# A change to a kernel

A Trainium2 kernel in Tile for eight cores. Each change is traced through the code before it is run; then its result is given, and at the end why.

## The inputs

From the reference program:

~~~python
D_MODEL = 1024
BATCH = 1
SEQ = 256
DEPTH = 1
MIX_WIDTH = D_MODEL
HEAD_DIM = 64
RWKV_WIDTH = MIX_WIDTH // 2
RWKV_HEADS = RWKV_WIDTH // HEAD_DIM
MOBA_WIDTH = MIX_WIDTH - RWKV_WIDTH
MOBA_HEADS = MOBA_WIDTH // HEAD_DIM
DECAY_LORA = 64
ICLR_LORA = 64
GATE_LORA = 128
DECAY_SCALE = math.exp(-0.5)
GN_EPS = 64e-5
MOBA_BLOCK = 256
MOBA_TOPK = 3
MOBA_Q_CHUNK = 32
MEM_LEN = 256
XATTN_HEADS = 4
XATTN_HEAD_DIM = D_MODEL // XATTN_HEADS
D_FF = 4 * D_MODEL
NORM_EPS = 1e-6
RWKV_IN = 3 * RWKV_WIDTH + DECAY_LORA + ICLR_LORA + GATE_LORA
MOBA_IN = 3 * MOBA_WIDTH
IN_WIDTH = RWKV_IN + MOBA_IN
kernel_name = "hymba_rwkv7_moba_xattn_sqrelu"
_drawn_inputs = setup_float32
def setup_float32(seed: int = 0) -> dict:
    key = jax.random.key(0)
    ks = jax.random.split(key, 26)
    L = DEPTH
    f32 = jnp.float32
    nrm = lambda k, shape, s: jax.random.normal(k, shape, f32) * s
    return {
        "x": nrm(ks[0], (BATCH, SEQ, D_MODEL), 1.0),
        "mem": nrm(ks[1], (BATCH, MEM_LEN, D_MODEL), 1.0),
        "norm_mix": 1.0 + nrm(ks[2], (L, D_MODEL), 0.02),
        "w_in": nrm(ks[3], (L, D_MODEL, IN_WIDTH), D_MODEL ** -0.5),
        "rwkv_mu": jax.random.uniform(ks[4], (L, RWKV_IN), f32),
        "rwkv_w0": jax.random.uniform(ks[5], (L, RWKV_WIDTH), f32, -3.0, 1.0),
        "rwkv_w_up": nrm(ks[6], (L, DECAY_LORA, RWKV_WIDTH), 0.1 * DECAY_LORA ** -0.5),
        "rwkv_a0": nrm(ks[7], (L, RWKV_WIDTH), 0.1),
        "rwkv_a_up": nrm(ks[8], (L, ICLR_LORA, RWKV_WIDTH), 0.1 * ICLR_LORA ** -0.5),
        "rwkv_g_up": nrm(ks[9], (L, GATE_LORA, RWKV_WIDTH), GATE_LORA ** -0.5),
        "rwkv_k_k": 0.85 + nrm(ks[10], (L, RWKV_WIDTH), 0.02),
        "rwkv_k_a": 1.0 + nrm(ks[11], (L, RWKV_WIDTH), 0.02),
        "rwkv_r_k": nrm(ks[12], (L, RWKV_HEADS, HEAD_DIM), 0.1),
        "rwkv_ln_w": 1.0 + nrm(ks[13], (L, RWKV_WIDTH), 0.02),
        "rwkv_ln_b": nrm(ks[14], (L, RWKV_WIDTH), 0.01),
        "w_mix_out": nrm(ks[15], (L, MIX_WIDTH, D_MODEL), MIX_WIDTH ** -0.5),
        "norm_xattn": 1.0 + nrm(ks[16], (L, D_MODEL), 0.02),
        "norm_mem": 1.0 + nrm(ks[17], (L, D_MODEL), 0.02),
        "w_xq": nrm(ks[18], (L, D_MODEL, D_MODEL), D_MODEL ** -0.5),
        "w_xkv": nrm(ks[19], (L, D_MODEL, 2 * D_MODEL), D_MODEL ** -0.5),
        "w_xo": nrm(ks[20], (L, D_MODEL, D_MODEL), D_MODEL ** -0.5),
        "norm_ffn": 1.0 + nrm(ks[21], (L, D_MODEL), 0.02),
        "w_ff1": nrm(ks[22], (L, D_MODEL, D_FF), D_MODEL ** -0.5),
        "w_ff2": nrm(ks[23], (L, D_FF, D_MODEL), D_FF ** -0.5),
        "norm_final": 1.0 + nrm(ks[24], (D_MODEL,), 0.02),
    }
def setup_float32(seed=0):
    import zlib
    import numpy as np
    out = dict(_drawn_inputs(seed))
    spreads = {}
    factors = {'norm_mix': 3.729,
     'rwkv_w_up': 8.0,
     'rwkv_a0': 3.055,
     'rwkv_a_up': 3.557,
     'rwkv_k_k': 200.0,
     'rwkv_k_a': 6.699,
     'rwkv_ln_w': 49.143,
     'rwkv_ln_b': 172.425,
     'norm_xattn': 8.0,
     'norm_mem': 8.0,
     'norm_ffn': 16.98,
     'norm_final': 23.547}
    for name, (base, spread) in spreads.items():
        noise = np.random.default_rng([zlib.crc32(name.encode()), seed]).standard_normal(out[name].shape)
        drawn = base * np.exp(spread * noise) if base else spread * noise
        out[name] = __import__('jax').numpy.asarray(drawn.astype(out[name].dtype))
    for name, factor in factors.items():
        out[name] = (out[name] * factor).astype(out[name].dtype)
    return out
def setup_inputs():
    return {k: jnp.asarray(v).astype(jnp.bfloat16) for k, v in setup_float32(0).items()}
~~~

## The kernel

This version passes the check below.

~~~python
import contextlib
import math
import numpy as np
import ml_dtypes
from concourse import mybir, bass
BF = mybir.dt.bfloat16
F32 = mybir.dt.float32
ACT = mybir.ActivationFunctionType
ALU = mybir.AluOpType
AX = mybir.AxisListType
GROUPS = [list(range(8))]
EPS = 1e-6
GN_EPS = 64e-5
SDEC = 0.5 * math.exp(-0.5)
def input_shard_spec():
    a = ("core_a", "core_b", "hbm")
    return {
        "rwkv_w0": (None, a),
        "rwkv_w_up": (None, None, a),
        "rwkv_a0": (None, a),
        "rwkv_a_up": (None, None, a),
        "rwkv_g_up": (None, None, a),
        "rwkv_k_k": (None, a),
        "rwkv_k_a": (None, a),
        "rwkv_r_k": (None, a, None),
        "rwkv_ln_w": (None, a),
        "rwkv_ln_b": (None, a),
        "w_xq": (None, None, ("core_a", "core_b")),
        "w_xo": (None, ("core_a", "core_b"), None),
        "w_ff1": (None, None, a),
        "w_ff2": (None, a, None),
    }
def _consts():
    i = np.arange(128)
    eye = np.eye(128, dtype=np.float32)
    up = (i[:, None] < i[None, :]).astype(np.float32)
    upi = (i[:, None] <= i[None, :]).astype(np.float32)
    def blk(n):
        return (i[:, None] // n == i[None, :] // n).astype(np.float32)
    def lev(l):
        return up * (blk(2 ** l) - blk(2 ** (l - 1)))
    obd = blk(64)
    late = [obd, 0.5 * lev(1), 0.5 * up.T, 0.5 * upi, up, upi] + [lev(l) + eye for l in range(2, 8)]
    late = np.concatenate(late, axis=1)
    t = i % 32
    g = (t[:, None] == t[None, :]).astype(np.float32)
    caus = np.where(i[None, :] <= i[:, None], 0.0, -1e30).astype(np.float32)
    r = np.arange(8)
    sel = (r[None, None, :] == 4 * r[None, :2, None] + (i // 32)[:, None, None]).astype(np.float32).reshape(128, 16)
    f = np.concatenate([g, caus, eye - obd / 64, sel], axis=1)
    bf = ml_dtypes.bfloat16
    return eye.astype(bf), eye, late.astype(bf), f
def kernel(tc, ins, outs):
    nc = tc.nc
    pid = nc.sync.partition_id()
    eye_np, eyef_np, late_np, f_np = _consts()
    c_eye = nc.inline_tensor(eye_np, name="ceye")
    c_eyef = nc.inline_tensor(eyef_np, name="ceyef")
    c_late = nc.inline_tensor(late_np, name="clate")
    c_f = nc.inline_tensor(f_np, name="cfp")
    with tc.sbuf_pool(name="sb", bufs=1) as sb, tc.psum_pool(name="psp", bufs=4) as pp, \
            tc.psum_pool(name="psq", bufs=2) as pq_, tc.psum_pool(name="psm", bufs=2) as pm_:
        def S(shape, dt, name):
            return sb.tile(shape, dt, name=name)
        def PS(name, dt=F32):
            return pp.tile([128, 512 if dt == F32 else 1024], dt, name=name, tag="ps")
        def PX(name, dt=F32):
            return pq_.tile([128, 512 if dt == F32 else 1024], dt, name=name, tag="px")
        def PM(name, dt=F32):
            return pm_.tile([128, 512 if dt == F32 else 1024], dt, name=name, tag="pm")
        mm = nc.tensor.matmul
        TT = nc.vector.tensor_tensor
        TS = nc.vector.tensor_scalar
        STT = nc.vector.scalar_tensor_tensor
        act = nc.scalar.activation
        w_in = ins["w_in"]
        mu = ins["rwkv_mu"]
        hd = pid // 2
        xt = S([128, 2, 1024], BF, "xt")
        ident = S([128, 128], BF, "ident")
        identf = S([128, 128], F32, "identf")
        nmix = S([8, 128], BF, "nmix")
        prow = S([9, 128], BF, "prow")
        prow2 = S([4, 128], BF, "prow2")
        wl = S([128, 8, 256], BF, "wl")
        wh = {}
        def load_head(nm, base):
            wh[nm] = S([128, 8, 64], BF, "w_" + nm)
            nc.sync.dma_start(
                out=wh[nm][:],
                in_=w_in[0, :, bass.ds(pid * 64 + base, 64)].rearrange("(k p) n -> p k n", p=128))
        nc.sync.dma_start(out=xt[:, 0, :], in_=ins["x"][0, 0:128, :])
        nc.sync.dma_start(out=xt[:, 1, :], in_=ins["x"][0, 128:256, :])
        nc.scalar.dma_start(out=ident[:], in_=c_eye[:, :])
        nc.scalar.dma_start(out=nmix[:], in_=ins["norm_mix"][0].rearrange("(k p) -> k p", p=128))
        nc.scalar.dma_start(out=identf[:], in_=c_eyef[:, :])
        nc.sync.dma_start(
            out=prow[0:3, 0:64],
            in_=mu[0, 0:1536].rearrange("(a b) -> a b", b=512)[:, bass.ds(pid * 64, 64)])
        load_head("k", 512)
        nc.sync.dma_start(out=prow[3:5, 0:64], in_=mu[0, 1536:1664].rearrange("(a b) -> a b", b=64))
        nc.sync.dma_start(out=wl[:], in_=w_in[0, :, 1536:1792].rearrange("(k p) n -> p k n", p=128))
        load_head("r", 0)
        warm = S([128, 256], BF, "warm")
        nc.vector.memset(warm[:], 0.0)
        wupbd = S([128, 128], BF, "wupbd")
        aupbd = S([128, 128], BF, "aupbd")
        gup = S([128, 64], BF, "gup")
        nmem = S([8, 128], BF, "nmem")
        for i, n in enumerate(("rwkv_w0", "rwkv_a0", "rwkv_k_k", "rwkv_k_a")):
            nc.gpsimd.dma_start(out=prow[5 + i:6 + i, 0:64], in_=ins[n][0:1, :])
        nc.vector.memset(wupbd[:], 0.0)
        nc.vector.memset(aupbd[:], 0.0)
        nc.gpsimd.dma_start(out=wupbd[0:64, 0:64], in_=ins["rwkv_w_up"][0])
        nc.gpsimd.dma_start(out=aupbd[0:64, 0:64], in_=ins["rwkv_a_up"][0])
        nhalf = S([128, 2], F32, "nhalf")
        nc.vector.memset(nhalf[:], -0.5)
        uT = S([128, 8, 257], BF, "uT")
        nc.vector.memset(uT[:, :, 0:1], 0.0)
        ones = S([128, 128], F32, "ones")
        nc.vector.memset(ones[:], 1.0)
        cs = S([128, 129], F32, "cs")
        nc.vector.memset(cs[:, 0:1], 0.0)
        rsf = S([128, 257], F32, "rsf")
        nc.vector.memset(rsf[:, 0:1], 0.0)
        rscp = S([128, 129], F32, "rscp")
        nc.vector.memset(rscp[0:64, 0:1], 0.0)
        late = S([128, 12, 128], BF, "late")
        lsrc = c_late[:, :].rearrange("p (a b) -> p a b", b=128)
        nc.sync.dma_start(out=late[:, 0:1, :], in_=lsrc[:, 0:1, :])
        nc.sync.dma_start(out=prow2[3:4, :], in_=mu[0:1, 1664:1792])
        nc.sync.dma_start(out=gup[:], in_=ins["rwkv_g_up"][0])
        nc.sync.dma_start(out=prow2[0:1, 0:64], in_=ins["rwkv_r_k"][0])
        for i, n in enumerate(("rwkv_ln_w", "rwkv_ln_b")):
            nc.sync.dma_start(out=prow2[1 + i:2 + i, 0:64], in_=ins[n][0:1, :])
        nc.sync.dma_start(out=nmem[:], in_=ins["norm_mem"][0].rearrange("(k p) -> k p", p=128))
        wmqk = S([128, 8, 2, 64], BF, "wmqk")
        wmv = S([128, 8, 64], BF, "wmv")
        for i in range(2):
            nc.sync.dma_start(
                out=wmqk[:, :, i, :],
                in_=w_in[0, :, bass.ds(pid * 64 + 1792 + 512 * i, 64)].rearrange("(k p) n -> p k n", p=128))
        load_head("v", 1024)
        nc.sync.dma_start(out=late[:, 1:6, :], in_=lsrc[:, 1:6, :])
        cf = S([128, 400], F32, "cf")
        nc.sync.dma_start(out=cf[:], in_=c_f[:, :])
        nc.sync.dma_start(out=late[:, 6:12, :], in_=lsrc[:, 6:12, :])
        nc.sync.dma_start(
            out=wmv[:], in_=w_in[0, :, bass.ds(pid * 64 + 2816, 64)].rearrange("(k p) n -> p k n", p=128))
        gmat, caus, cbd = cf[:, 0:128], cf[:, 128:256], cf[:, 256:384]
        sel = cf[:, 384:400].rearrange("p (a r) -> p a r", r=8)
        obd, m_z1, m_lo, m_rb = late[:, 0, :], late[:, 1, :], late[:, 2, :], late[:, 3, :]
        m_k = late[:, 4:6, :]
        memt = S([128, 2, 1024], BF, "memt")
        nc.sync.dma_start(out=memt[:], in_=ins["mem"][0].rearrange("(b p) n -> p b n", p=128))
        wxk = S([128, 8, 256], BF, "wxk")
        wxv = S([128, 8, 256], BF, "wxv")
        wxo = S([128, 2, 4, 128], BF, "wxo")
        def load_kv(i, w):
            return nc.sync.dma_start(
                out=w[:],
                in_=ins["w_xkv"][0, :, bass.ds(hd * 256 + 1024 * i, 256)].rearrange("(k p) n -> p k n", p=128))
        def load_xo(d):
            return nc.sync.dma_start(
                out=wxo[:, d],
                in_=ins["w_xo"][0, 128 * d:128 * d + 128, :].rearrange("p (j b c) -> p j (b c)", j=4, b=2)[
                    :, :, bass.ds((pid % 2) * 128, 128)])
        load_kv(0, wxk)
        load_kv(1, wxv)
        for d in range(2):
            load_xo(d)
        wmix = S([128, 8, 1024], BF, "wmix")
        for i in range(2):
            nc.sync.dma_start(
                out=wmix[64 * i:64 * i + 64, :, :],
                in_=ins["w_mix_out"][0, 512 * i:512 * i + 512, :].rearrange("(r p) n -> p r n", p=64))
        wxq = S([128, 8, 256], BF, "wxq")
        nc.sync.dma_start(out=wxq[:], in_=ins["w_xq"][0].rearrange("(k p) n -> p k n", p=128))
        xres = S([128, 256], BF, "xres")
        for j in range(4):
            nc.sync.dma_start(
                out=xres[32 * j:32 * j + 32, :], in_=ins["x"][0, bass.ds(pid * 32, 32), 256 * j:256 * j + 256])
        gains = {}
        def load_gain(n):
            g = S([128, 256], BF, "g_" + n)
            src = ins[n][0] if n != "norm_final" else ins[n]
            for j in range(4):
                nc.sync.dma_start(
                    out=g[32 * j:32 * j + 32, :], in_=src[256 * j:256 * j + 256].unsqueeze(0).broadcast_to([32, 256]))
            gains[n] = g
        load_gain("norm_xattn")
        load_gain("norm_ffn")
        load_gain("norm_final")
        wf1 = S([128, 8, 512], BF, "wf1")
        wf2 = S([128, 4, 1024], BF, "wf2")
        def after(d, inst):
            tc.add_manual_dep(
                d.ins, inst.ins.name,
                mybir.DependencyInfo(mybir.DependencyClass.Sync, mybir.DependencyReason.DATA), reason="dma order")
        def col(t, i):
            return t[:, i:i + 1]
        ET = mybir.EngineType
        sched = tc.manual_schedule(engines={ET.PE, ET.DVE, ET.Activation, ET.Pool})
        sched.__enter__()
        def heat(n, after=None, width=256):
            with tc.issue_after(after.ins) if after is not None else contextlib.nullcontext():
                pw = PX("pwarm")
                for _ in range(n):
                    mm(pw[:, 0:width], lhsT=warm[:, 0:128], rhs=warm[:, 0:width], start=True, stop=True)
        def powm(x, name, n):
            r = S([128, n], F32, name)
            nc.gpsimd.tensor_tensor(out=r[:], in0=x, in1=nhalf[:, 0:n], op=ALU.pow)
            return r
        heat(16)
        psn = PS("psn", BF)
        nc.tensor.transpose(psn[:, 0:8], nmix[:], ident[0:8, 0:8])
        gT = S([128, 8], F32, "gT")
        nc.vector.tensor_copy(out=gT[:], in_=psn[:, 0:8])
        ssx = S([128, 2], F32, "ssx")
        msx = S([128, 2], F32, "msx")
        rsx = S([128, 2], F32, "rsx")
        for b in range(2):
            junk = S([128, 1024], BF, f"xjunk{b}")
            act(out=junk[:], in_=xt[:, b, :], func=ACT.Square, accum_out=ssx[:, b:b + 1])
        def x_rs(b):
            TS(out=msx[:, b:b + 1], in0=ssx[:, b:b + 1], scalar1=1.0 / 1024, scalar2=EPS, op0=ALU.mult, op1=ALU.add)
            nc.gpsimd.tensor_tensor(out=rsx[:, b:b + 1], in0=msx[:, b:b + 1], in1=nhalf[:, 0:1], op=ALU.pow)
        pts = []
        for k in range(8):
            pt = (PS if k < 4 else PX if k < 6 else PM)(f"x_pt{k}", BF)
            pts.append(pt)
            for b in range(2):
                nc.tensor.transpose(pt[:, 128 * b:128 * b + 128], xt[:, b, 128 * k:128 * k + 128], ident[:])
            if k < 6:
                TS(out=uT[:, k, 1:257], in0=pt[:, 0:256], scalar1=col(gT, k), scalar2=None, op0=ALU.mult)
            else:
                act(out=uT[:, k, 1:257], in_=pt[:, 0:256], func=ACT.Copy, scale=col(gT, k))
            if k == 0:
                x_rs(0)
            if k == 4:
                x_rs(1)
        nc.gpsimd.tensor_copy(out=prow[0:9, 64:128], in_=prow[0:9, 0:64])
        nc.gpsimd.tensor_copy(out=wupbd[64:128, 64:128], in_=wupbd[0:64, 0:64])
        nc.gpsimd.tensor_copy(out=aupbd[64:128, 64:128], in_=aupbd[0:64, 0:64])
        heat(6)
        def zcp(w, name, PS=PS):
            ps = PS("z_" + name)
            for k in range(8):
                for c in range(2):
                    mm(ps[64 * c:64 * c + 64, 0:129], lhsT=w[:, k, :], rhs=uT[:, k, 128 * c:128 * c + 129],
                       start=(k == 0), stop=(k == 7))
            return ps
        def mix_a(ps, n, rst, name):
            zs = S([128, n + 1], F32, "zs_" + name)
            TT(out=zs[:], in0=ps[:, 0:n + 1], in1=rst[:, 0:n + 1], op=ALU.mult)
            return zs
        def mix_b(zs, i, n, dt, name):
            t = S([128, n], F32, "mt_" + name)
            m = S([128, n], dt, "m_" + name)
            act(out=t[:], in_=zs[:, 1:n + 1], func=ACT.Copy, scale=col(OM, i))
            return t, m
        def mix_c(zs, tm, i, n):
            t, m = tm
            STT(out=m[:], in0=zs[:, 0:n], scalar=col(P, i), in1=t[:], op0=ALU.mult, op1=ALU.add)
            return m
        pz_k = zcp(wh["k"], "k")
        prs = PX("prs")
        for b in range(2):
            mm(prs[:, 128 * b:128 * b + 128], lhsT=rsx[:, b:b + 1].broadcast_to([128, 128]), rhs=identf[:],
               start=True, stop=True)
        psp_ = PX("pspar", BF)
        nc.tensor.transpose(psp_[:, 0:9], prow[:], ident[0:9, 0:9])
        P = S([128, 13], F32, "P")
        OM = S([128, 13], F32, "OM")
        HP = S([128, 13], F32, "HP")
        C0 = S([128, 1], F32, "C0")
        nc.vector.tensor_copy(out=rscp[64:128, 0:129], in_=prs[64:128, 127:256])
        nc.scalar.copy(out=rscp[0:64, 1:129], in_=prs[0:64, 0:128])
        nc.vector.tensor_copy(out=P[:, 0:9], in_=psp_[:, 0:9])
        nc.gpsimd.tensor_scalar(out=OM[:, 0:5], in0=P[:, 0:5], scalar1=-1.0, scalar2=1.0, op0=ALU.mult, op1=ALU.add)
        nc.gpsimd.tensor_scalar(out=HP[:, 5:9], in0=P[:, 5:9], scalar1=0.5, scalar2=None, op0=ALU.mult)
        nc.gpsimd.tensor_scalar(out=C0[:], in0=HP[:, 8:9], scalar1=-1.0, scalar2=1.0, op0=ALU.mult, op1=ALU.add)
        nc.scalar.copy(out=rsf[:, 1:257], in_=prs[:, 0:256])
        pz_wd = zcp(wl[:, :, 0:64], "wd")
        pz_ad = zcp(wl[:, :, 64:128], "ad")
        zs_k = mix_a(pz_k, 128, rscp, "k")
        mtk = mix_b(zs_k, 1, 128, F32, "k")
        zs_wd = mix_a(pz_wd, 128, rscp, "wd")
        mk = mix_c(zs_k, mtk, 1, 128)
        mtwd = mix_b(zs_wd, 3, 128, F32, "wd")
        zs_ad = mix_a(pz_ad, 128, rscp, "ad")
        sq = S([128, 128], BF, "sq")
        act(out=sq[:], in_=mk[:], func=ACT.Square, scale=col(P, 7))
        mwd = mix_c(zs_wd, mtwd, 3, 128)
        mtad = mix_b(zs_ad, 4, 128, BF, "ad")
        pz_r = zcp(wh["r"], "r", PM)
        nc.gpsimd.tensor_copy(out=prow2[0:3, 64:128], in_=prow2[0:3, 0:64])
        psp2 = PS("pspar2", BF)
        nc.tensor.transpose(psp2[:, 0:4], prow2[:], ident[0:4, 0:4])
        nc.vector.tensor_copy(out=P[:, 9:13], in_=psp2[:, 0:4])
        nc.gpsimd.tensor_scalar(
            out=OM[:, 12:13], in0=P[:, 12:13], scalar1=-1.0, scalar2=1.0, op0=ALU.mult, op1=ALU.add)
        pgd = PX("psgd")
        def gd_mm(ks):
            for k in ks:
                mm(pgd[:, 0:257], lhsT=wl[:, k, 128:256], rhs=uT[:, k, :], start=(k == 0), stop=(k == 7))
        gd_mm(range(0, 8))
        G = {}
        def spread2_a(src, name, a, b, op0, op1):
            p2 = PS(name + "_p2")
            mm(p2[:, 0:2], lhsT=src, rhs=obd[:, 0:128:64], start=True, stop=True)
            x = S([128, 2], F32, name + "_x")
            TS(out=x[:], in0=p2[:, 0:2], scalar1=a, scalar2=b, op0=op0, op1=op1)
            return powm(x[:], name + "_r", 2)
        def spread2_b(r, name):
            pb = PS(name + "_pb")
            for c in range(2):
                G["last"] = mm(pb[64 * c:64 * c + 64, 0:128], lhsT=r[:, c:c + 1].broadcast_to([128, 64]),
                               rhs=identf[:], start=True, stop=True)
            return pb
        rkk = spread2_a(sq[:], "kk", 1e-24, 1.0, ALU.max, ALU.mult)
        twd = S([128, 128], BF, "twd")
        act(out=twd[:], in_=mwd[:], func=ACT.Tanh)
        mad = mix_c(zs_ad, mtad, 4, 128)
        psw = PS("psw")
        mm(psw[:, 0:128], lhsT=wupbd[:], rhs=twd[:], start=True, stop=True)
        psa = PS("psa")
        mm(psa[:, 0:128], lhsT=aupbd[:], rhs=mad[:], start=True, stop=True)
        th = S([128, 128], F32, "th")
        act(out=th[:], in_=psw[:, 0:128], func=ACT.Tanh, scale=0.5, bias=col(HP, 5))
        zs_r = mix_a(pz_r, 128, rscp, "r")
        ta = S([128, 128], F32, "ta")
        act(out=ta[:], in_=psa[:, 0:128], func=ACT.Tanh, scale=0.5, bias=col(HP, 6))
        pqk = PX("pqk")
        for k in range(8):
            if k == 3:
                inv = spread2_b(rkk, "kk")
            mm(pqk[:, 0:256], lhsT=wmqk[:, k, :, :], rhs=uT[:, k, 1:257], start=(k == 0), stop=(k == 7))
        pz_v = zcp(wh["v"], "v", PM)
        zs_gd = mix_a(pgd, 256, rsf, "gd")
        mtgd = mix_b(zs_gd, 12, 256, F32, "gd")
        mtr = mix_b(zs_r, 0, 128, F32, "r")
        nc.vector.tensor_tensor_scan(
            out=cs[:, 1:129], data0=ones[:], data1=th[:], initial=0.0, op0=ALU.add, op1=ALU.add)
        cb = S([128, 2], F32, "cb")
        TS(out=cb[:, 0:1], in0=cs[:, 64:65], scalar1=SDEC, scalar2=None, op0=ALU.mult)
        TS(out=cb[:, 1:2], in0=cs[:, 64:65], scalar1=-SDEC, scalar2=None, op0=ALU.mult)
        EW = S([128, 129], F32, "EW")
        EWi = S([128, 128], F32, "EWi")
        emid = S([128, 1], F32, "emid")
        act(out=EW[:], in_=cs[:], func=ACT.Exp, scale=-SDEC, bias=cb[:, 0:1])
        act(out=EWi[:], in_=cs[:, 1:129], func=ACT.Exp, scale=SDEC, bias=cb[:, 1:2])
        act(out=emid[:], in_=cs[:, 64:65], func=ACT.Exp, scale=-SDEC)
        kkn = S([128, 128], F32, "kkn")
        STT(out=kkn[:], in0=mk[:], scalar=col(P, 7), in1=inv[:, 0:128], op0=ALU.mult, op1=ALU.mult)
        b2 = S([128, 128], F32, "b2")
        STT(out=b2[:], in0=ta[:], scalar=1.0, in1=kkn[:], op0=ALU.add, op1=ALU.mult)
        ar = S([128, 2, 128], BF, "ar")
        STT(out=ar[:, 0, :], in0=kkn[:], scalar=-1.0, in1=EW[:, 0:128], op0=ALU.mult, op1=ALU.mult)
        be = S([128, 128], BF, "be")
        TT(out=be[:], in0=b2[:], in1=EWi[:], op=ALU.mult)
        ka = S([128, 128], F32, "ka")
        nc.gpsimd.tensor_scalar(out=ka[:], in0=ta[:], scalar1=col(HP, 8), scalar2=C0[:], op0=ALU.mult, op1=ALU.add)
        kp = S([128, 128], F32, "kp")
        nc.gpsimd.tensor_tensor(out=kp[:], in0=mk[:], in1=ka[:], op=ALU.mult)
        kap = S([128, 128], BF, "kap")
        nc.gpsimd.tensor_tensor(out=kap[:], in0=kp[:], in1=EWi[:], op=ALU.mult)
        mgd = mix_c(zs_gd, mtgd, 12, 256)
        tg = S([128, 256], F32, "tg")
        act(out=tg[:], in_=mgd[:], func=ACT.Tanh, scale=0.5)
        sg = S([128, 256], BF, "sg")
        nc.gpsimd.tensor_scalar(out=sg[:], in0=tg[:], scalar1=0.5, scalar2=0.5, op0=ALU.mult, op1=ALU.add)
        Z1, M, RB, RA = [None] * 2, [None] * 2, [None] * 2, [None] * 2
        pas, pks, AKRK = [], [], []
        for c in range(2):
            s = slice(64 * c, 64 * c + 64)
            pa = PS(f"pa{c}")
            mm(pa[:, 128:256], lhsT=be[s, :], rhs=ar[s, 0, :], start=True, stop=True)
            i_pa = mm(pa[:, 0:128], lhsT=ar[s, 0, :], rhs=be[s, :], start=True, stop=True)
            pas.append(pa)
        for c in range(2):
            z = S([128, 128], BF, f"z1_{c}")
            TT(out=z[:], in0=pas[c][:, 128:256], in1=m_z1, op=ALU.mult)
            Z1[c] = z
            m = S([128, 128], BF, f"m0_{c}")
            TT(out=m[:], in0=pas[c][:, 0:128], in1=m_lo, op=ALU.mult)
            M[c] = m
        mr = mix_c(zs_r, mtr, 0, 128)
        TT(out=ar[:, 1, :], in0=mr[:], in1=EW[:, 1:129], op=ALU.mult)
        zs_v = mix_a(pz_v, 128, rscp, "v")
        mtv = mix_b(zs_v, 2, 128, F32, "v")
        mv = mix_c(zs_v, mtv, 2, 128)
        sched.__exit__(None, None, None)
        psv = PX("psv")
        mm(psv[:, 0:128], lhsT=mv[:], rhs=cbd, start=True, stop=True)
        Vt = S([128, 2, 64], BF, "Vt")
        i_vt = nc.scalar.copy(out=Vt[:], in_=psv[:, 0:128].rearrange("p (a b) -> p a b", b=64))
        pqb = []
        for c in range(2):
            s = slice(64 * c, 64 * c + 64)
            pk = PM(f"pk{c}")
            mm(pk[:, 0:256], lhsT=kap[s, :], rhs=ar[s, :, :], start=True, stop=True)
            mm(pk[:, 256:384], lhsT=be[s, :], rhs=ar[s, 1, :], start=True, stop=True)
            pks.append(pk)
            k_ = S([128, 2, 128], BF, f"akrk_{c}")
            TT(out=k_[:, 0, :], in0=pk[:, 0:128], in1=m_k[:, 0, :], op=ALU.mult)
            AKRK.append(k_)
            RA[c] = S([128, 64 * (c + 1)], BF, f"rai_{c}")
        pat = PX("pat", BF)
        nc.tensor.transpose(pat[:, 0:128], ar[:, 0, :], ident[:])
        nc.scalar.copy(out=RA[1][:, 64:128], in_=pat[:, 64:128])
        gg = S([128, 128], F32, "gg")
        glw = S([128, 128], F32, "glw")
        bg = S([128, 128], F32, "bg")
        bv = S([128, 128], F32, "bv")
        ysend = S([128, 256], BF, "ysend")
        side = []
        def add(fn):
            side.append(fn)
        def run(n=1):
            for _ in range(n):
                if side:
                    side.pop(0)()
        @add
        def _():
            G["bon"] = S([128, 128], BF, "bon")
            nc.gpsimd.tensor_scalar(out=kp[:], in0=kp[:], scalar1=col(P, 9), scalar2=None, op0=ALU.mult)
            nc.gpsimd.tensor_tensor(out=G["bon"][:], in0=mr[:], in1=kp[:], op=ALU.mult)
        mq = S([64, 256], BF, "mq")
        mkk = S([64, 256], BF, "mkk")
        mvt = S([128, 2, 64], BF, "mvt")
        @add
        def _():
            TT(out=mq[:], in0=pqk[0:64, 0:256], in1=rsf[0:64, 1:257], op=ALU.mult)
        @add
        def _():
            G["pmv"] = PX("pmv")
            for b in range(2):
                for k in range(8):
                    mm(G["pmv"][:, 64 * b:64 * b + 64], lhsT=uT[:, k, 1 + 128 * b:129 + 128 * b], rhs=wmv[:, k, :],
                       start=(k == 0), stop=(k == 7))
            TT(out=mkk[:], in0=pqk[64:128, 0:256], in1=rsf[64:128, 1:257], op=ALU.mult)
        @add
        def _():
            for b in range(2):
                act(out=mvt[:, b, :], in_=G["pmv"][:, 64 * b:64 * b + 64], func=ACT.Copy, scale=col(rsx, b))
            G["pg"] = PX("psg")
            for c in range(2):
                mm(G["pg"][64 * c:64 * c + 64, 0:128], lhsT=gup[:], rhs=sg[:, 128 * c:128 * c + 128],
                   start=True, stop=True)
            mm(G["pg"][:, 128:256], lhsT=obd, rhs=G["bon"][:], start=True, stop=True)
        @add
        def _():
            act(out=glw[:], in_=G["pg"][:, 0:128], func=ACT.Copy, scale=col(P, 10))
            nc.scalar.copy(out=gg[:], in_=G["pg"][:, 0:128])
            TT(out=bv[:], in0=G["pg"][:, 128:256], in1=mv[:], op=ALU.mult)
            nc.gpsimd.tensor_scalar(out=bv[:], in0=bv[:], scalar1=col(P, 11), scalar2=None, op0=ALU.add)
            nc.gpsimd.tensor_tensor(out=bg[:], in0=bv[:], in1=gg[:], op=ALU.mult)
        A = [dict(), dict()]
        def att1(b):
            w = 128 * (b + 1)
            A[b]["ps"] = pss = PX(f"pss{b}")
            mm(pss[:, 0:w], lhsT=mq[:, 128 * b:128 * b + 128], rhs=mkk[:, 0:w], start=True, stop=True)
        def att2(b):
            w = 128 * (b + 1)
            pss = A[b]["ps"]
            A[b]["sc"] = sc = S([128, w], F32, f"sc{b}")
            TT(out=sc[:, w - 128:w], in0=pss[:, w - 128:w], in1=caus, op=ALU.add)
            if b:
                nc.scalar.copy(out=sc[:, 0:128], in_=pss[:, 0:128])
            mx = S([128, 1], F32, f"mx{b}")
            nc.vector.tensor_reduce(out=mx[:], in_=sc[:], axis=AX.X, op=ALU.max, negate=True)
            A[b]["mx"] = mx8 = S([128, 1], F32, f"mx8{b}")
            nc.gpsimd.tensor_scalar(out=mx8[:], in0=mx[:], scalar1=0.125, scalar2=None, op0=ALU.mult)
        def att3(b):
            w = 128 * (b + 1)
            A[b]["pe"] = pe = S([128, w], F32, f"pe{b}")
            A[b]["sm"] = sm = S([128, 1], F32, f"sm{b}")
            act(out=pe[:], in_=A[b]["sc"][:], func=ACT.Exp, bias=A[b]["mx"][:], scale=0.125, accum_out=sm[:])
            ri = S([128, 1], F32, f"ri{b}")
            nc.vector.reciprocal(out=ri[:], in_=sm[:])
            A[b]["pn"] = pn = S([128, w], BF, f"pn{b}")
            TS(out=pn[:], in0=pe[:], scalar1=ri[:], scalar2=None, op0=ALU.mult)
        def att4(b):
            w = 128 * (b + 1)
            ppt = PX(f"ppt{b}", BF)
            for i in range(b + 1):
                nc.tensor.transpose(ppt[:, 128 * i:128 * i + 128], A[b]["pn"][:, 128 * i:128 * i + 128], ident[:])
            A[b]["pT"] = pT = S([128, w], BF, f"pT{b}")
            nc.scalar.copy(out=pT[:], in_=ppt[:, 0:w])
        def att5(b):
            po = PX(f"po{b}")
            for i in range(b + 1):
                mm(po[64:128, 0:128], lhsT=mvt[:, i, :], rhs=A[b]["pT"][:, 128 * i:128 * i + 128],
                   start=(i == 0), stop=(i == b))
            nc.scalar.copy(out=ysend[64:128, 128 * b:128 * b + 128], in_=po[64:128, 0:128])
        gM = S([128, 8], F32, "gM")
        mT = S([128, 8, 256], BF, "mT")
        rsmf = S([128, 256], F32, "rsmf")
        VO = S([128, 2, 512], BF, "VO")
        KV = {"K": S([128, 2, 256], BF, "KT"), "V": S([128, 2, 256], BF, "VT")}
        rsm = S([128, 2], F32, "rsm")
        ssm = S([128, 2], F32, "ssm")
        def mem_g():
            pmn = PM("pmn", BF)
            nc.tensor.transpose(pmn[:, 0:8], nmem[:], ident[0:8, 0:8])
            nc.vector.tensor_copy(out=gM[:], in_=pmn[:, 0:8])
        def mem_sq(b):
            junk = S([128, 1024], BF, f"mjunk{b}")
            act(out=junk[:], in_=memt[:, b, :], func=ACT.Square, accum_out=ssm[:, b:b + 1])
            if b:
                ms = S([128, 2], F32, "msm")
                nc.gpsimd.tensor_scalar(
                    out=ms[:], in0=ssm[:], scalar1=1.0 / 1024, scalar2=EPS, op0=ALU.mult, op1=ALU.add)
                nc.gpsimd.tensor_tensor(out=rsm[:], in0=ms[:], in1=nhalf[:], op=ALU.pow)
        def mem_t(k):
            pt = PM(f"m_pt{k}", BF)
            for b in range(2):
                nc.tensor.transpose(pt[:, 128 * b:128 * b + 128], memt[:, b, 128 * k:128 * k + 128], ident[:])
            if k % 2:
                act(out=mT[:, k, :], in_=pt[:, 0:256], func=ACT.Copy, scale=col(gM, k))
            else:
                TS(out=mT[:, k, :], in0=pt[:, 0:256], scalar1=col(gM, k), scalar2=None, op0=ALU.mult)
        def mem_rs():
            pms = PM("pms")
            for b in range(2):
                mm(pms[:, 128 * b:128 * b + 128], lhsT=rsm[:, b:b + 1].broadcast_to([128, 128]), rhs=identf[:],
                   start=True, stop=True)
            nc.scalar.copy(out=rsmf[:], in_=pms[:, 0:256])
        def kv_p(nm, d):
            w = wxk if nm == "K" else wxv
            pk_ = PM(f"p{nm}{d}")
            for k in range(8):
                mm(pk_[:, 0:256], lhsT=w[:, k, 128 * d:128 * d + 128], rhs=mT[:, k, :], start=(k == 0), stop=(k == 7))
            TT(out=KV[nm][:, d, :], in0=pk_[:, 0:256], in1=rsmf[:], op=ALU.mult)
        def vo_p(mb):
            pv_ = PM(f"pVO{mb}")
            for d in range(2):
                mm(pv_[:], lhsT=KV["V"][:, d, 128 * mb:128 * mb + 128], rhs=wxo[:, d].rearrange("p j c -> p (j c)"),
                   start=(d == 0), stop=(d == 1))
            e = nc.scalar.copy if mb else nc.vector.tensor_copy
            e(out=VO[:, mb, :], in_=pv_[:])
        memside = [mem_g] + [lambda k=k: mem_t(k) for k in range(8)]
        memside += [lambda b=b: mem_sq(b) for b in range(2)] + [mem_rs]
        keyside = [lambda: kv_p("K", 0), lambda: kv_p("K", 1)]
        valside = [lambda: kv_p("V", 0), lambda: kv_p("V", 1), lambda: vo_p(0), lambda: vo_p(1)]
        IZ = [None] * 2
        for l in range(1, 8):
            nIZ, nM, nRA = [None] * 2, [None] * 2, [None] * 2
            for c in range(2):
                if l < 7:
                    pA = PS(f"pA{c}_{l}")
                    mm(pA[:, 0:128], lhsT=ident[:], rhs=ident[:], start=True, stop=False)
                    if l == 1:
                        mm(pA[:, 0:128], lhsT=M[c][:], rhs=ident[:], start=False, stop=False)
                        mm(pA[:, 0:128], lhsT=M[c][:], rhs=Z1[c][:], start=False, stop=True)
                    else:
                        mm(pA[:, 0:128], lhsT=M[c][:], rhs=IZ[c][:], start=False, stop=True)
                    nIZ[c] = S([128, 128], BF, f"iz{c}_{l + 1}")
                    TT(out=nIZ[c][:], in0=pA[:, 0:128], in1=late[:, 4 + l + 1, :], op=ALU.mult)
                if l < 6:
                    pB = PS(f"pB{c}_{l}")
                    if l == 1:
                        mm(pB[:, 0:128], lhsT=ident[:], rhs=M[c][:], start=True, stop=False)
                        mm(pB[:, 0:128], lhsT=Z1[c][:], rhs=M[c][:], start=False, stop=True)
                    else:
                        mm(pB[:, 0:128], lhsT=IZ[c][:], rhs=M[c][:], start=True, stop=True)
                    nM[c] = S([128, 128], BF, f"m{c}_{l}")
                    nc.scalar.copy(out=nM[c][:], in_=pB[:, 0:128])
            if l == 1:
                for c in range(2):
                    p0 = PS(f"pr{c}")
                    mm(p0[:, 0:64], lhsT=AKRK[c][:, 0, :], rhs=Vt[:, c, :], start=True, stop=True)
                    nc.scalar.copy(out=RA[c][:, 0:64], in_=p0[:, 0:64])
            for c in range(2):
                w = 64 * (c + 1)
                pC = PS(f"pC{c}_{l}")
                if l == 1:
                    mm(pC[:, 0:w], lhsT=ident[:], rhs=RA[c][:], start=True, stop=False)
                    mm(pC[:, 0:w], lhsT=Z1[c][:], rhs=RA[c][:], start=False, stop=True)
                else:
                    if l == 3:
                        i_l3 = i_l7
                    i_l7 = mm(pC[:, 0:w], lhsT=IZ[c][:], rhs=RA[c][:], start=True, stop=True)
                nRA[c] = S([128, w], BF, f"ra{c}_{l}")
                if c == 0:
                    nc.vector.tensor_copy(out=nRA[c][:], in_=pC[:, 0:w])
                else:
                    nc.scalar.copy(out=nRA[c][:], in_=pC[:, 0:w])
            IZ, M, RA = nIZ, nM, nRA
            if l == 1:
                for c in range(2):
                    rb = S([128, 128], BF, f"rb_{c}")
                    TT(out=rb[:], in0=pks[c][:, 256:384], in1=m_rb, op=ALU.mult)
                    RB[c] = rb
                    TT(out=AKRK[c][:, 1, :], in0=pks[c][:, 128:256], in1=m_k[:, 1, :], op=ALU.mult)
                bks = S([128, 2, 128], BF, "bks")
                nc.gpsimd.tensor_scalar(
                    out=bks[:, 0, :], in0=be[:], scalar1=EW[:, 128:129], scalar2=0.5, op0=ALU.mult, op1=ALU.mult)
                nc.gpsimd.tensor_scalar(
                    out=bks[:, 1, :], in0=kap[:], scalar1=EW[:, 128:129], scalar2=None, op0=ALU.mult)
            if l == 5:
                pbk = PS("pbk", BF)
                for i in range(2):
                    nc.tensor.transpose(pbk[:, 128 * i:128 * i + 128], bks[:, i, :], ident[:])
                bkt = S([128, 2, 64], BF, "bkt")
                nc.scalar.copy(out=bkt[:], in_=pbk[:, 0:256].rearrange("p (a b) -> p a b", b=128)[:, :, 0:64])
            if l > 1 and l < 7:
                heat(1, i_l7)
        run(20)
        pst = PS("pst")
        mm(pst[64:128, 0:64], lhsT=bkt[:, 1, :], rhs=Vt[:, 0, :], start=True, stop=False)
        mm(pst[64:128, 0:64], lhsT=bkt[:, 0, :], rhs=RA[0][:], start=False, stop=True)
        ST = S([128, 64], BF, "ST")
        TS(out=ST[64:128, :], in0=pst[64:128, 0:64], scalar1=emid[64:128, :], scalar2=None, op0=ALU.mult)
        ph = PS("ph")
        mm(ph[64:128, 0:128], lhsT=RA[1][:, 64:128], rhs=RB[1][:], start=True, stop=True)
        HT = S([128, 128], BF, "HT")
        TT(out=HT[64:128, :], in0=ph[64:128, 0:128], in1=ar[64:128, 1, :], op=ALU.add)
        py = PS("py")
        mm(py[0:64, 0:128], lhsT=Vt[:, 0, :], rhs=AKRK[0][:, 1, :], start=True, stop=False)
        mm(py[0:64, 0:128], lhsT=RA[0][:], rhs=RB[0][:], start=False, stop=True)
        mm(py[64:128, 0:128], lhsT=Vt[:, 1, :], rhs=AKRK[1][:, 1, :], start=True, stop=False)
        mm(py[64:128, 0:128], lhsT=RA[1][:, 0:64], rhs=RB[1][:], start=False, stop=False)
        mm(py[64:128, 0:128], lhsT=ST[64:128, :], rhs=HT[64:128, :], start=False, stop=True)
        ysq = S([128, 128], BF, "ysq")
        act(out=ysq[:], in_=py[:, 0:128], func=ACT.Square)
        yg = S([128, 128], F32, "yg")
        TT(out=yg[:], in0=py[:, 0:128], in1=glw[:], op=ALU.mult)
        rgn = spread2_a(ysq[:], "gn", 1.0 / 64, GN_EPS, ALU.mult, ALU.add)
        yrs = spread2_b(rgn, "gn")
        i_gn = G["last"]
        yn = S([128, 128], F32, "yn")
        TT(out=yn[:], in0=yg[:], in1=yrs[:, 0:128], op=ALU.mult)
        for c in range(2):
            s = slice(64 * c, 64 * c + 64)
            TT(out=ysend[0:64, 128 * c:128 * c + 128], in0=yn[s, :], in1=bg[s, :], op=ALU.add)
        for f in (att1, att2, att3, att4, att5):
            f(1)
            f(0)
        with tc.issue_after(i_l3.ins), tc.issue_after(i_vt.ins):
            for f in memside:
                f()
        with tc.issue_after(i_l7.ins):
            for f in keyside + valside:
                f()
        heat(10, i_gn)
        yall = S([128, 8, 32], BF, "yall")
        with tc.collective(replica_groups=GROUPS, shared_outs=[yall[:]], sems=1) as cc:
            inc = cc.remote_dma_broadcast_einops(
                yall[:], ysend[:].rearrange("p (s f) -> p s f", f=32),
                remote_sem=cc.sems[0], rearrange="R p S f -> S p R f")
            cc.wait_inc(cc.sems[0], inc, acquire=[yall[:]])
        def project(lhs, w, name):
            ps = PS("pj_" + name)
            for k in range(8):
                for j in range(4):
                    mm(ps[32 * j:32 * j + 32, 0:256], lhsT=lhs(k), rhs=w[:, k, 256 * j:256 * j + 256],
                       start=(k == 0), stop=(k == 7))
            return ps
        def mean_sq(h, name, out=None):
            junk = S([128, 256], BF, name + "_j")
            part = S([128, 1], F32, name + "_part")
            act(out=junk[:], in_=h[:], func=ACT.Square, accum_out=part[:])
            pt = PS(name + "_pt")
            mm(pt[:, 0:1], lhsT=gmat, rhs=part[:], start=True, stop=True)
            ms = None
            if out is None:
                ms = S([128, 1], F32, name + "_ms")
                out = ms[:]
            TS(out=out, in0=pt[:, 0:1], scalar1=1.0 / 1024, scalar2=EPS, op0=ALU.mult, op1=ALU.add)
            return ms
        def turned(src, name):
            pt = PS(name + "_ptr", BF)
            for hh in range(2):
                G["last"] = nc.tensor.transpose(
                    pt[:, 128 * hh:128 * hh + 128], src[:, 128 * hh:128 * hh + 128], ident[:])
            return pt
        def turn(src, name, eng):
            pt = turned(src, name)
            o = S([128, 2, 4, 32], BF, name + "_T")
            nc.vector.tensor_copy(out=o[:], in_=pt[:, 0:256].rearrange("p (h j t) -> p h j t", h=2, j=4))
            return o
        def gained(h, n):
            o = S([128, 256], BF, "hg_" + n)
            TT(out=o[:], in0=h[:], in1=gains[n][:], op=ALU.mult)
            return o
        flag = S([128, 2], BF, "flag")
        i_y = nc.gpsimd.tensor_copy(out=flag[:, 0:1], in_=yall[:, 0, 0:1])
        after(nc.sync.dma_start(out=wf1[:], in_=ins["w_ff1"][0].rearrange("(k p) n -> p k n", p=128)), i_y)
        pm = project(lambda k: yall[:, k, :], wmix, "mix")
        h1 = S([128, 256], F32, "h1")
        TT(out=h1[:], in0=pm[:, 0:256], in1=xres[:], op=ALU.add)
        hpay = S([128, 256], BF, "hpay")
        pht = turned(gained(h1, "norm_xattn"), "hT")
        ms1 = mean_sq(h1, "n1")
        nc.vector.tensor_copy(
            out=hpay[:].rearrange("p (h j t) -> p h j t", h=2, j=4),
            in_=pht[:, 0:256].rearrange("p (h j t) -> p h j t", h=2, j=4))
        heat(14, G["last"])
        hall = S([128, 8, 256], BF, "hall")
        mall = S([128, 8, 1], F32, "mall")
        with tc.collective(replica_groups=GROUPS, shared_outs=[hall[:], mall[:]], sems=2) as cc:
            inc0 = cc.remote_dma_broadcast_einops(
                mall[:], ms1[:], remote_sem=cc.sems[0], repeat="R p f -> S p R f")
            inc = cc.remote_dma_broadcast_einops(
                hall[:], hpay[:], remote_sem=cc.sems[1], repeat="R p f -> S p R f")
            cc.wait_inc(cc.sems[0], inc0, acquire=[mall[:]])
            cc.wait_inc(cc.sems[1], inc, acquire=[hall[:]])
        msel = S([128, 2, 8], F32, "msel")
        i_h = nc.gpsimd.tensor_tensor(
            out=msel[:], in0=mall[:].rearrange("p r o -> p o r").broadcast_to([128, 2, 8]),
            in1=sel, op=ALU.mult)
        after(nc.sync.dma_start(out=wf2[:], in_=ins["w_ff2"][0].rearrange("(k p) n -> p k n", p=128)), i_h)
        mst = S([128, 2], F32, "mst")
        nc.vector.tensor_reduce(out=mst[:], in_=msel[:], axis=AX.X, op=ALU.add)
        rst = powm(mst[:], "rst", 2)
        r16 = S([128, 2], F32, "r16")
        nc.gpsimd.tensor_scalar(out=r16[:], in0=rst[:], scalar1=1.0 / 16, scalar2=None, op0=ALU.mult)
        hv = hall[:].rearrange("p r (h j t) -> p r h j t", h=2, j=4)
        qT = S([128, 2, 256], BF, "qT")
        for d in range(2):
            pq = PS(f"pq{d}")
            for k in range(8):
                mm(pq[:, 0:256], lhsT=wxq[:, k, 128 * d:128 * d + 128], rhs=hv[:, :, k % 2, k // 2, :],
                   start=(k == 0), stop=(k == 7))
            (nc.vector.tensor_copy if d else nc.scalar.copy)(out=qT[:, d, :], in_=pq[:, 0:256])
        eT = S([128, 2, 2, 128], BF, "eT")
        for tt in range(2):
            psx = PS(f"psx{tt}")
            for d in range(2):
                mm(psx[:, 0:256], lhsT=qT[:, d, 128 * tt:128 * tt + 128], rhs=KV["K"][:, d, :],
                   start=(d == 0), stop=(d == 1))
            xmx = S([128, 1], F32, f"xmx{tt}")
            nc.vector.tensor_reduce(out=xmx[:], in_=psx[:, 0:256], axis=AX.X, op=ALU.max, negate=True)
            nb = S([128, 1], F32, f"nb{tt}")
            TT(out=nb[:], in0=xmx[:], in1=r16[:, tt:tt + 1], op=ALU.mult)
            xe = S([128, 256], F32, f"xe{tt}")
            xsm = S([128, 1], F32, f"xsm{tt}")
            act(out=xe[:], in_=psx[:, 0:256], func=ACT.Exp, bias=nb[:], scale=r16[:, tt:tt + 1], accum_out=xsm[:])
            xri = S([128, 1], F32, f"xri{tt}")
            nc.vector.reciprocal(out=xri[:], in_=xsm[:])
            en = S([128, 256], BF, f"en{tt}")
            TS(out=en[:], in0=xe[:], scalar1=xri[:], scalar2=None, op0=ALU.mult)
            pe_ = turned(en, f"eT{tt}")
            nc.scalar.copy(out=eT[:, :, tt, :], in_=pe_[:, 0:256].rearrange("p (m t) -> p m t", m=2))
        xpart = S([128, 8, 128], BF, "xpart")
        for tt in range(2):
            pxo = PS(f"pxo{tt}")
            for s_ in range(4):
                for mb in range(2):
                    for j in range(4):
                        i_xo = mm(pxo[32 * j:32 * j + 32, 128 * s_:128 * s_ + 128], lhsT=eT[:, mb, tt, 32 * s_:32 * s_ + 32],
                           rhs=VO[:, mb, 128 * j:128 * j + 128], start=(mb == 0), stop=(mb == 1))
            o = xpart[:, 4 * tt:4 * tt + 4, :]
            i_ = pxo[:].rearrange("p (s c) -> p s c", s=4)
            if tt == 0:
                nc.vector.tensor_copy(out=o, in_=i_)
            else:
                nc.scalar.copy(out=o, in_=i_)
        heat(6, i_xo)
        xrecv = S([128, 8, 128], BF, "xrecv")
        with tc.collective(replica_groups=GROUPS, shared_outs=[xrecv[:]], sems=1) as cc:
            inc = cc.remote_dma_broadcast_einops(
                xrecv[:], xpart[:], remote_sem=cc.sems[0], rearrange="R p S f -> S p R f")
            cc.wait_inc(cc.sems[0], inc, acquire=[xrecv[:]])
        pxs = PS("pxs")
        for h in range(4):
            mm(pxs[:, 0:256], lhsT=ident[:], rhs=xrecv[:, 2 * h:2 * h + 2, :], start=(h == 0), stop=(h == 3))
        h2 = S([128, 256], F32, "h2")
        TT(out=h2[:], in0=pxs[:, 0:256], in1=h1[:], op=ALU.add)
        fT = turn(gained(h2, "norm_ffn"), "fT", 0)
        heat(16, G["last"])
        ms2 = mean_sq(h2, "n2")
        rq2 = S([128, 1], F32, "rq2")
        nc.vector.reciprocal(out=rq2[:], in_=ms2[:])
        fall = S([128, 8, 256], BF, "fall")
        with tc.collective(replica_groups=GROUPS, shared_outs=[fall[:]], sems=1) as cc:
            inc = cc.remote_dma_broadcast_einops(
                fall[:], fT[:].rearrange("p h j t -> p (h j t)"), remote_sem=cc.sems[0], repeat="R p f -> S p R f")
            cc.wait_inc(cc.sems[0], inc, acquire=[fall[:]])
        fv = fall[:].rearrange("p r (h j t) -> p r h j t", h=2, j=4)
        aT = S([128, 4, 8, 32], BF, "aT")
        pgs = [PS(f"pg{s2}") for s2 in range(4)]
        def ff1(i):
            pf = PX(f"pf{i}")
            for k in range(8):
                mm(pf[:, 0:256], lhsT=wf1[:, k, 128 * i:128 * i + 128], rhs=fv[:, :, k % 2, k // 2, :],
                   start=(k == 0), stop=(k == 7))
            rl = S([128, 256], F32, f"rl{i}")
            act(out=rl[:], in_=pf[:, 0:256], func=ACT.Relu)
            TT(out=aT[:, i].rearrange("p r t -> p (r t)"), in0=rl[:], in1=rl[:], op=ALU.mult)
        def ff2(i):
            for s_ in range(8):
                for j in range(4):
                    G["ff2"] = mm(pgs[s_ // 2][32 * j:32 * j + 32, 256 * (s_ % 2):256 * (s_ % 2) + 256], lhsT=aT[:, i, s_, :],
                       rhs=wf2[:, i, 256 * j:256 * j + 256], start=(i == 0 and s_ % 2 == 0), stop=(i == 3 and s_ % 2 == 1))
        ff1(0)
        ff1(1)
        ff2(0)
        ff1(2)
        ff2(1)
        ff1(3)
        ff2(2)
        ff2(3)
        fpart = S([128, 8, 256], BF, "fpart")
        for s2 in range(4):
            pf = pgs[s2]
            if s2 % 2 == 0:
                nc.vector.tensor_copy(out=fpart[:, 2 * s2:2 * s2 + 2, :], in_=pf[:].rearrange("p (a b) -> p a b", a=2))
            else:
                nc.scalar.copy(out=fpart[:, 2 * s2:2 * s2 + 2, :], in_=pf[:].rearrange("p (a b) -> p a b", a=2))
        heat(12, G["ff2"])
        frecv = S([128, 8, 256], BF, "frecv")
        with tc.collective(replica_groups=GROUPS, shared_outs=[frecv[:]], sems=1) as cc:
            inc = cc.remote_dma_broadcast_einops(
                frecv[:], fpart[:], remote_sem=cc.sems[0], rearrange="R p S f -> S p R f")
            cc.wait_inc(cc.sems[0], inc, acquire=[frecv[:]])
        pr = PS("pr")
        for r in range(8):
            mm(pr[:, 0:256], lhsT=ident[:], rhs=frecv[:, r, :], start=(r == 0), stop=(r == 7))
        h3 = S([128, 256], F32, "h3")
        STT(out=h3[:], in0=pr[:, 0:256], scalar=rq2[:], in1=h2[:], op0=ALU.mult, op1=ALU.add)
        rs3 = powm(mean_sq(h3, "n3")[:], "rs3", 1)
        fin = S([128, 256], BF, "fin")
        STT(out=fin[:], in0=h3[:], scalar=rs3[:], in1=gains["norm_final"][:], op0=ALU.mult, op1=ALU.mult)
        finall = S([128, 8, 256], BF, "finall")
        with tc.collective(replica_groups=GROUPS, shared_outs=[finall[:]], sems=1) as cc:
            inc = cc.remote_dma_broadcast_einops(
                finall[:], fin[:], remote_sem=cc.sems[0], repeat="R p f -> S p R f")
            cc.wait_inc(cc.sems[0], inc, acquire=[finall[:]])
        for j in range(4):
            eng = nc.sync if j % 2 == 0 else nc.scalar
            eng.dma_start(
                out=outs[0][0, :, 256 * j:256 * j + 256].rearrange("(r t) c -> t r c", t=32),
                in_=finall[32 * j:32 * j + 32, :, :])
~~~

## The check

Each version is built for the chip and then run in the instruction-level simulator with its race detector on. The run must end, and the outputs must be finite and agree with the reference within bounds. A version can fail by a data race, a semaphore race, a deadlock, NaN or inf, wrong values, a read of memory that it has not written, or a refusal by the build. The simulator fills memory that was never written with NaN and refuses most reads of bytes that still belong to an earlier tile. Tile gives a tile its slot at its first write; tiles of one tag take their slots in the order in which the code first writes them, while other ready work may be reordered; a deadlock over slots is found when the kernel is built. The race detector takes semaphore waits and drains, with what follows from them, as order. Queue order serves between TensorE's matmuls and transposes, except in the row-tile case below; on another engine it does not order a compute instruction's write after an earlier compute instruction's read, whatever the distance. It also counts as data races, when nothing orders them, two engines on one PSUM bank and 32-partition quadrant, reads included; two matmuls from different row tiles of one tiling mode into one bank and quadrant; and two Pool instructions in which different Q7 cores both read or both write the same 16 partitions, the cores being counted from each operand's start partition. A wait on an engine's compute instruction covers its earlier compute instructions. Most reads of SBUF or PSUM bytes last written under another tensor's name are refused, padding included.

## Change 1, to the kernel above

~~~diff
--- before.py
+++ after.py
@@ -507,7 +507,9 @@
             nc.vector.tensor_copy(out=gM[:], in_=pmn[:, 0:8])
         def mem_sq(b):
             junk = S([128, 1024], BF, f"mjunk{b}")
-            act(out=junk[:], in_=memt[:, b, :], func=ACT.Square, accum_out=ssm[:, b:b + 1])
+            nc.gpsimd.scalar_tensor_tensor(
+                out=junk[:], in0=memt[:, b, :], scalar=1.0, in1=memt[:, b, :], op0=ALU.mult, op1=ALU.mult,
+                accum_out=ssm[:, b:b + 1])
             if b:
                 ms = S([128, 2], F32, "msm")
                 nc.gpsimd.tensor_scalar(
@@ -588,7 +590,7 @@
                 else:
                     nc.scalar.copy(out=nRA[c][:], in_=pC[:, 0:w])
             IZ, M, RA = nIZ, nM, nRA
-            if l == 1:
+            if l == 3:
                 for c in range(2):
                     rb = S([128, 128], BF, f"rb_{c}")
                     TT(out=rb[:], in0=pks[c][:, 256:384], in1=m_rb, op=ALU.mult)
@@ -605,8 +607,6 @@
                     nc.tensor.transpose(pbk[:, 128 * i:128 * i + 128], bks[:, i, :], ident[:])
                 bkt = S([128, 2, 64], BF, "bkt")
                 nc.scalar.copy(out=bkt[:], in_=pbk[:, 0:256].rearrange("p (a b) -> p a b", b=128)[:, :, 0:64])
-            if l > 1 and l < 7:
-                heat(1, i_l7)
         run(20)
         pst = PS("pst")
         mm(pst[64:128, 0:64], lhsT=bkt[:, 1, :], rhs=Vt[:, 0, :], start=True, stop=False)
~~~

### Trace

1. Hunks.
- Hunk 1: in `mem_sq(b)` the ScalarE Square becomes `nc.gpsimd.scalar_tensor_tensor` with `accum_out`. It reads `memt[:, b, :]` twice and writes `mjunk{b}` ([128,1024] bf16) and `ssm[:, b:b+1]` (fp32), all in SBUF.
- Hunk 2: the block that writes `rb_{c}`, `AKRK[c][:, 1, :]` and `bks` moves from `l == 1` to `l == 3`. It reads `pks[c]` (tag "pm", 2 slots), `be`, `kap` and `EW`.
- Hunk 3: `heat(1, i_l7)` for l = 2..6 is removed: five `pwarm` tiles of tag "px" and their matmuls.

2. Hunk 1, legality. Does any operand lie in PSUM? `memt`, `junk` and `ssm` come from `S(...)`, so GpSimd can reach them. All three start at partition 0 and span 128 partitions, so core k reads and writes its own 16. The passing code uses only `tensor_tensor`, `tensor_scalar` and `tensor_copy` on GpSimd for compute; its `STT` is `nc.vector.scalar_tensor_tensor`. The Trainium skill, GPSIMD Engine Reference, lists memset, copy, tensor_tensor, iota, gather/scatter and a reduce along partitions, and sends reductions along the free dimension to VectorE. A per-partition accumulator is described for VectorE and ScalarE only. On whether GpSimd accepts this opcode with `accum_out`, the Trainium skill does not say. The suspicion stays open.

3. Hunk 1, values and order. The expression is (x·1.0)·x = x². If `accum_out` sums along the free dimension, column b holds the sum of 1024 squares, as before. Trip b=0 writes `ssm[:,0:1]`, trip b=1 writes `ssm[:,1:2]`, and then `ms` reads both columns on the same engine. Queue order alone would not serve, but this is a read-after-write on tile `ssm`, for which Tile emits the wait. Both columns are written before that read. `memt` is written by its DMA, a tracked dependency. Neighbours on Pool (`bks`, `bon`, `bv`, `mx8`) use full 128-partition operands from partition 0, so no two different cores meet on one group of 16.

4. Hunk 2, readers. Who reads the moved results first? `bks` is read at `l == 5` by the transposes into `pbk`, and 3 < 5. `RB[c]` is read by `ph` and `py` after the loop. `AKRK[c][:, 1, :]` is read by `py` after the loop. `p0` at l=1 reads `AKRK[c][:, 0, :]`, written before the loop. At l=3 the later write of half 1 follows that read, on different bytes. Each byte is written under its name before it is read.

5. Hunk 2, "pm" slots. The order of first writes is x_pt6, x_pt7, z_r, z_v, pk0, pk1, pmn, m_pt0..7, pms, pK0, pK1, pV0, pV1, pVO0, pVO1. pk0 and pk1 hold both slots until their last reads, now at the end of l=3. Can `pmn` waiting for a slot close a cycle? The release of both slots needs the four DVE `TT`s. These read `pks[c]`, `m_rb` and `m_k`, none of which depends on `memside`. The loop body uses only "ps" tiles. `memside` is issued under `tc.issue_after(i_l3.ins)`. At l=3, c=0, `i_l3` takes the pC matmul of l=2, c=1; at c=1 it is overwritten with the pC matmul of l=3, c=0. So `pmn` could not start before level 3 in any case. The block lies after `sched.__exit__`, so Tile orders it. No cycle forms.

6. Hunk 2, bank collision. `pk{c}` is written by TensorE before the loop and read only by VectorE (columns 0:128 early, 128:384 now later). The next TensorE write to that bank is `pmn` or `m_pt0`, which waits on the release after those reads. One engine holds the bank at a time.

7. Hunk 3. `warm` and `pwarm` feed no result. The waits that go are slot waits on "px" and the NoSync edge to `i_l7`. The "px" order becomes pqk, psv, pat, pmv, psg, pss1. pqk holds one slot until `mq` and `mkk` are written; psv, pat and pmv can pass through the other. psv is released by the `Vt` copy, pat by the `RA[1]` copy, pmv by the `mvt` activations. psg can take pqk's slot after `mkk`, which needs only pqk and `rsf`. Each release depends on earlier tiles alone, so the chain resolves. `i_l7` is still assigned for `issue_after`.

8. Weighing. Hunks 2 and 3 close: the readers come after l=3, and the slots of pk0 and pk1 are freed by reads with no later dependency. The one open item is the fused square-and-sum on GpSimd. It is met at build time, before any schedule. The documented features of this engine include no free-axis accumulator output, which makes a refusal the likeliest result. If the build accepts it, steps 3 to 7 point to a pass. The forecast is a refusal by the build, with moderate confidence.

Verdict before the run: the build refuses it (chance of passing: 38 in 100).

### Result

The version was refused by the build.

~~~text
ValueError: I-874: Engine Pool is invalid for TensorScalarPtr instruction. Must be DVE. A scalar_tensor_tensor runs only on the Vector engine (DVE), and the compiler refuses the program. Use nc.vector.scalar_tensor_tensor
~~~

## Trying a fix

Step 2 left this open and step 8 forecast it: I-874's TensorScalarPtr is hunk 1's `nc.gpsimd.scalar_tensor_tensor`, refused on Pool for its opcode. The repair keeps the square on Pool as `tensor_tensor` and sums it with `nc.vector.tensor_reduce`; both forms already pass elsewhere.

~~~diff
--- before.py
+++ after.py
@@ -508,7 +508,6 @@
         def mem_sq(b):
             junk = S([128, 1024], BF, f"mjunk{b}")
-            nc.gpsimd.scalar_tensor_tensor(
-                out=junk[:], in0=memt[:, b, :], scalar=1.0, in1=memt[:, b, :], op0=ALU.mult, op1=ALU.mult,
-                accum_out=ssm[:, b:b + 1])
+            nc.gpsimd.tensor_tensor(out=junk[:], in0=memt[:, b, :], in1=memt[:, b, :], op=ALU.mult)
+            nc.vector.tensor_reduce(out=ssm[:, b:b + 1], in_=junk[:], axis=AX.X, op=ALU.add)
             if b:
                 ms = S([128, 2], F32, "msm")
~~~

No `scalar_tensor_tensor` remains on Pool. Tile orders the square, the DVE sum and Pool's read of `ssm`. The sum now takes squares rounded to bf16, but 1024 roundings mostly average out and the sum is written in fp32. No tile grows, and no PSUM slot is added. The remaining risk is a fault in hunks 2 or 3 that the build refusal hid; steps 5 to 7 find their slot chains closed. A pass is likely. Chance of passing: 88 in 100.

The patched version passed the check.

The run confirms that the patched version builds and passes the simulator, though it was not run on a chip. It cures the fault: the squares stay on Pool, and the sum becomes a separate VectorE instruction. This gives up the fused accumulation, puts the sum on VectorE's queue and rounds each square to bf16 first. No other printed Pool call needs mending. No run tested hunk 2 or 3 alone.

## Why change 1 failed

The deciding rule comes from the message and concerns engine and opcode; it names neither `accum_out` nor the operands. Before the change, the square and sum in `mem_sq(b)` were one ScalarE `act`, and every `scalar_tensor_tensor` call in the kernel went through `STT`, which is bound to `nc.vector`. The Pool `tensor_scalar` calls with pointer scalars such as `col(HP, 8)` are a different call, which builds.

On a chip. The build refuses this version, so no program exists and nothing reaches a chip.

The trace in hindsight. Step 2 reached the deciding line but left the question open. Step 8's forecast of a refusal was right; its reason, "no free-axis accumulator output", is not the one that the message gives, which refuses the opcode on Pool. That reason rested on which features are documented. Step 3's sum on Pool was never run, because the patched version sums on VectorE. The patched version keeps hunks 2 and 3 as they were, and its pass agrees with steps 4 to 7 in the simulator. No second fault showed.

To carry over. When a change moves an instruction to another engine, check first that the engine accepts that opcode, before tracing operands and order: `scalar_tensor_tensor` builds only on VectorE, even though GpSimd takes `tensor_tensor` and `tensor_scalar`.
